# A change to a kernel

A Trainium2 kernel in raw Bass. Each change is traced through the code before it is run; then its result is given, and at the end why.

## The inputs

From the reference program:

~~~python
D_MODEL = 1024
BATCH = 1
SEQ = 1024
DEPTH = 2
N_A = DEPTH // 2
N_B = DEPTH - N_A
RET_HEADS = 4
RET_QK_DIM = D_MODEL // RET_HEADS
RET_V_DIM = 2 * D_MODEL // RET_HEADS
RET_CHUNK = 128
ROPE_BASE = 10000.0
RET_IN_WIDTH = 2 * RET_HEADS * RET_QK_DIM + 2 * RET_HEADS * RET_V_DIM
FOX_HEADS = 16
FOX_HEAD_DIM = D_MODEL // FOX_HEADS
Q_BLOCK = 128
FORGET_BIAS_CENTER = 2.0
D_FF = 4 * D_MODEL
EPS = 1e-6
MAX_POS_OFFSET = 4096
kernel_name = "yoco_retention_forgetting_attention_adaln"
_drawn_inputs = setup_inputs
def setup_inputs(seed: int = 0) -> dict:
    key = jax.random.key(seed)
    ks = jax.random.split(key, 24)
    f32 = jnp.float32
    D = D_MODEL
    def w(k, shape, fan_in, s=1.0):
        return jax.random.normal(k, shape, f32) * (s * fan_in ** -0.5)
    def gain(k, shape):
        return 1.0 + 0.02 * jax.random.normal(k, shape, f32)
    x = jax.random.normal(ks[0], (BATCH, SEQ, D), f32)
    c = jax.random.normal(ks[1], (BATCH, D), f32)
    offset = jax.random.randint(ks[2], (BATCH, 1), 0, MAX_POS_OFFSET, dtype=jnp.int32)
    positions = offset + jnp.arange(SEQ, dtype=jnp.int32)[None, :]
    return {
        "x": x,
        "c": c,
        "positions": positions,
        "norm_mix_gain": gain(ks[3], (DEPTH, D)),
        "norm_mlp_gain": gain(ks[4], (DEPTH, D)),
        "w_ada": w(ks[5], (DEPTH, D, 6 * D), D, 0.5),
        "b_ada": 0.02 * jax.random.normal(ks[6], (DEPTH, 6 * D), f32),
        "w_mlp_in": w(ks[7], (DEPTH, D, D_FF), D),
        "w_mlp_out": w(ks[8], (DEPTH, D_FF, D), D_FF),
        "ret_w_in": w(ks[9], (N_A, D, RET_IN_WIDTH), D),
        "ret_norm_gain": gain(ks[10], (N_A, RET_HEADS, RET_V_DIM)),
        "ret_w_out": w(ks[11], (N_A, RET_HEADS * RET_V_DIM, D), RET_HEADS * RET_V_DIM),
        "kv_norm_gain": gain(ks[12], (D,)),
        "kv_w_ada": w(ks[13], (D, 2 * D), D, 0.5),
        "kv_b_ada": 0.02 * jax.random.normal(ks[14], (2 * D,), f32),
        "kv_w": w(ks[15], (D, 2 * D + FOX_HEADS), D),
        "forget_bias": FORGET_BIAS_CENTER + 0.1 * jax.random.normal(ks[16], (FOX_HEADS,), f32),
        "k_norm_gain": gain(ks[17], (FOX_HEAD_DIM,)),
        "fox_w_in": w(ks[18], (N_B, D, 2 * D), D),
        "q_norm_gain": gain(ks[19], (N_B, FOX_HEAD_DIM)),
        "fox_w_out": w(ks[20], (N_B, D, D), D),
    }
def setup_inputs(seed=0):
    import zlib
    import numpy as np
    out = dict(_drawn_inputs(seed))
    spreads = {}
    factors = {'norm_mix_gain': 7.494,
     'norm_mlp_gain': 4.746,
     'ret_norm_gain': 8.0,
     'kv_norm_gain': 31.413,
     'kv_b_ada': 8.0,
     'forget_bias': 8.0,
     'k_norm_gain': 32.922,
     'q_norm_gain': 32.906}
    for name, (base, spread) in spreads.items():
        noise = np.random.default_rng([zlib.crc32(name.encode()), seed]).standard_normal(out[name].shape)
        drawn = base * np.exp(spread * noise) if base else spread * noise
        out[name] = __import__('jax').numpy.asarray(drawn.astype(out[name].dtype))
    for name, factor in factors.items():
        out[name] = (out[name] * factor).astype(out[name].dtype)
    return out
~~~

## The kernel

This version passes the check below. Parts that the changes do not touch are left out, as marked.

~~~python
from contextlib import ExitStack
import numpy as np
import concourse.bass as bass
from concourse import mybir
ALU = mybir.AluOpType
ACT = mybir.ActivationFunctionType
AX = mybir.AxisListType
F32 = mybir.dt.float32
F32R = mybir.dt.float32r
BF16 = mybir.dt.bfloat16
I32 = mybir.dt.int32
P = 128
D = 1024
S = 1024
KT = D // P
HALF = 512
# ... lines 17 to 57 left out
def build(nc, x, vec_a, vec_b, forget_bias, positions, w_ada, kv_w_ada, w_mlp_in, w_mlp_out, ret_w_in,
          ret_w_out, kv_w, fox_w_in, fox_w_out, ret_decay, out):
    with ExitStack() as ctx:
# ... lines 61 to 73 left out
        ((h_hi, h_lo), (rq, rk, rv, rg, rdec, qdec, rs, k_tok, qd), (q1, k1, q2, k2, fv, fog, row_mask), (out_stage,),
         (ada_first,), (a_bufs,), (_, xa_hi, _, xa_lo)) = region(
# ... lines 76 to 87 left out
        (z_hi, z_lo), (stage, cosT, sinT), (_, wf), (_, q2_first, k2_first), (
            _, rq_first, rk_first, rv_first), (_, sq_low) = region(
# ... lines 90 to 97 left out
        w_raw = sb("w_raw", [P, 2, 2048])
        w_hi = sb("w_hi", [P, 2, 2048], F32R)
        w_lo = sb("w_lo", [P, 2, 2048], F32R)
        (misc,), (sq_high,), (q1_first, k1_first) = region(
            20 * 1024, [("misc", [P, 5, S], F32)], [("sq_high", [P, 2, S], F32R)], [("q1_first", [P, S], F32R), ("k1_first", [P, S], F32R)])
# ... lines 103 to 122 left out
        ada_row = misc[0:1, 4, :]
# ... lines 124 to 126 left out
        t_stage = misc[:, 0:4, :].rearrange("p a (b n) -> p (a b) n", n=HALF)
        z_tail = misc[:, 0:4, :]
        ada_raw = misc[:, 0:2, :]
        ada_acc = misc[:, 2, :]
        ada_rest = misc[:, 3, :]
        y_ret = misc[:, 0:2, :].rearrange("p a (b n) -> p (a b) n", n=HALF)
        y_sq = misc[:, 2, :].rearrange("p (b n) -> p b n", n=HALF)
        z_ret = misc[:, 3, :].rearrange("p (b n) -> p b n", n=HALF)
        rstd_ret = misc[:, 4, 0:HALF]
        y_acc = misc[:, 4, HALF:S]
        probs = misc[:, 0:4, :].rearrange("p a (b n) -> p (a b) n", n=HALF)
        y_fox = misc[:, 4, :]
        fv_first = stage[:, 4, :].rearrange("p (b n) -> p b n", n=P)
        qk_hi = misc[:, 3:5, :].bitcast(F32R)
# ... lines 141 to 144 left out
        f_hi_row, f_lo_row, plus_row = (misc[0:FOX_HEADS, n, :] for n in (1, 0, 2))
# ... lines 146 to 162 left out
        def h_temp(b, pos):
            if b in (0, 3):
                return stage[:, pos % 4, 0:HALF]
            return misc[:, 2 + pos % 4 // 2, half(pos % 2)]
# ... lines 167 to 175 left out
        t_s, z_s = scratch("t_s", (7, 14, P, HALF)), scratch("z_s", (4, P, S))
# ... lines 177 to 184 left out
        hi_done, lo_done = sem("hi_done"), sem("lo_done")
# ... lines 186 to 190 left out
        xn_ready, h_hi_done, h_lo_done = sem("xn_ready"), sem("h_hi_done"), sem("h_lo_done")
# ... lines 192 to 226 left out
        t_spilled, z_spilled, t_done = sem("t_spilled"), sem("z_spilled"), sem("t_done")
        blk_a_loaded = [[sem(f"blk_a_loaded{i}_{j}") for j in range(2)] for i in range(4)]
        piece_b_loaded = [sem(f"piece_b_loaded{i}") for i in range(5)]
        sum_a_done = sem("sum_a_done")
        ring_a_hi, ring_a_lo = sem("ring_a_hi"), sem("ring_a_lo")
        ring_b_hi, ring_b_lo = sem("ring_b_hi"), sem("ring_b_lo")
# ... lines 233 to 244 left out
        def head_parts(h):
            def head(src):
                return src[h // 2, h % 2 * 64:h % 2 * 64 + 64, :]
# ... lines 248 to 270 left out
        squared = misc[:, 0:2, :]
# ... lines 272 to 276 left out
        SLABS = (8, 6)
        NS, NP = len(SLABS), 7 * len(SLABS)
        P_OF = [(b, i) for b in range(NS) for i in range(7)]
        ADDS = (((0, 0),), ((0, 0),), ((0, 1),), ((1, 1),), ((1, 0), (1, 1)), ((0, 1),), ((1, 0),))
        RING_X = 4
        ring_of, pieces_of, holder, src_of, src_holder = [], [], {}, [], {}
        for b, kh in enumerate(SLABS):
            for i in range(7):
                mine = []
                for part in range(kh // 2):
# ... lines 287 to 290 left out
                    src = 4 if e < 4 else e % 4
                    src_of.append((src, src_holder.get(src), sum(t == src for t, _, _ in src_of) + 1))
                    src_holder[src] = e
                    mine.append(e)
                pieces_of.append(mine)
        NE = len(ring_of)
        SRC_LOADS = [sum(t == src for t, _, _ in src_of) for src in range(5)]
        prod_of = {e: n for n, mine in enumerate(pieces_of) for e in mine}
        mid_of, adds_of, tile_adds, n_mid, n_add = {}, {}, {}, 0, 0
        for n, (b, i) in enumerate(P_OF):
            for e in pieces_of[n][:-1]:
                n_mid += 1
                mid_of[e] = n_mid
            for m in range(4):
                for at in ADDS[i]:
                    before = tile_adds.get((at, m), 0)
                    n_add += 1
                    adds_of.setdefault((n, m), []).append((at, before, n_add))
                    tile_adds[at, m] = n_add
        N_MID, N_ADD = n_mid, n_add
        def ring_a(t, slot):
            if slot == RING_X:
                return xa_hi[:] if t is w_hi else xa_lo[:]
            return t[:, slot // 2, slot % 2 * S:slot % 2 * S + S]
        def ring_b(t, slot):
            if slot == RING_X:
                return xb_hi[:] if t is z_hi else xb_lo[:]
# ... lines 318 to 320 left out
        A11, A12, A21, A22, S1 = range(5)
        PROD_A = (A11, A12, A11, S1, A21, A12, A22)
        SUMS = ((S1, A21, A22, ALU.add), (A21, A11, A21, ALU.subtract), (A11, S1, A11, ALU.subtract),
                (A12, A12, A11, ALU.subtract))
        SUM_OF = {3: 0, 4: 1, 2: 2, 5: 3}
        def split_done(layer, b, i):
            return layer * NE + pieces_of[b * 7 + i][-1] + 1
        def sums_done(layer, b, n, x):
            at = layer * 2 * sum(SLABS) + 2 * sum(SLABS[:b])
            return at + (3 * (SLABS[b] // 2) + x if n == 3 else 3 * x + n) + 1
        def wait_piece_free(eng, layer, e):
            n = prod_of[e]
            if e == pieces_of[n][-1]:
                eng.wait_ge(o_full, layer * 4 * NP + 4 * n + 4)
# ... lines 335 to 338 left out
        def _(sp):
# ... lines 340 to 342 left out
            def load_pair(p, slot, src, first=False):
                if not first:
                    sp.wait_ge(lo_done, p - 1)
                dst = w_raw[:, slot, :].rearrange("p (k m) -> p k m", k=src.shape[1])
                sp.dma_start(dst, src).then_inc(w_loaded[slot], 16)
            def in_pair(w, col):
                return in_w(w)[:, :, bass.ds(col, 256)]
            def out_pair(w, row, j):
                rows = w[bass.ds(row, 512), :].rearrange("(k p) n -> p k n", p=P)
                return rows[:, :, j * 512:(j + 1) * 512]
            def half_pair(w, j, col):
                return w[j * 512:(j + 1) * 512, bass.ds(col, 512)].rearrange("(k p) n -> p k n", p=P)
            def ada_load(chunk, k, w, col):
                sp.wait_ge(ada_acc_done, chunk * 8 + (k - 9))
                sp.dma_start(ada_raw[:, k % 2, :], w[k * P:(k + 1) * P, bass.ds(col, 1024)])\
                  .then_inc(ada_loaded[k % 2], 16)
            sp.wait_ge(stage_dma[5], 16)
            for n in range(2):
                sp.dma_start(ada_first[:, 4 * n:4 * n + 4, :],
                             in_w(w_ada[0])[:, 4 * n:4 * n + 4, 0:D]).then_inc(ada_first_loaded[n], 16)
            sp.wait_ge(mean_ready, 1)
            load_pair(0, 0, in_pair(ret_w_in, 0), first=True)
            for n, (k0, k1) in enumerate(ADA_PIECES):
                sp.dma_start(ada_first[:, KT + k0:KT + k1, :],
                             in_w(w_ada[0])[:, k0:k1, D:2 * D]).then_inc(ada_first_loaded[2 + n], 16)
            sp.wait_ge(a_full, KT)
            sp.wait_ge(sq_ready, 8)
            load_pair(1, 1, in_pair(ret_w_in, 256), first=True)
            def body(p, srcs, chunk, w_a, col_a):
                for j in range(2):
                    load_pair(p + (2 + j), j, srcs[j])
                    for k in range(4 * j, 4 * j + 4):
                        ada_load(chunk, k, w_a, col_a)
            with sp.Fori(0, 3) as i:
                body(i * 2 + W_QK, [in_pair(ret_w_in, i * 512 + 512 + 256 * j) for j in range(2)],
                     i + 2, w_ada[0], i * 1024 + 2048)
            body(W_V - 2, [half_pair(ret_w_in, j, 2048) for j in range(2)], 5, w_ada[0], 5120)
            with sp.Fori(0, 3) as i:
                body(i * 2 + W_V, [half_pair(ret_w_in, j, i * 512 + 2560) for j in range(2)],
                     i + 6, w_ada[1], i * 1024)
            for i, (w_a, col_a) in enumerate([(w_ada[1], 3072), (w_ada[1], 4096), (w_ada[1], 5120), (kv_w_ada, 0)]):
                body(i * 2 + W_G - 2, [in_pair(ret_w_in, i * 512 + 4096 + 256 * j) for j in range(2)],
                     i + 9, w_a, col_a)
            body(W_G + 6, [out_pair(ret_w_out, 0, j) for j in range(2)], 13, kv_w_ada, 1024)
            with sp.Fori(1, RET_HEADS) as h:
                for j in range(2):
                    load_pair(h * 2 + (W_RET + j), j, out_pair(ret_w_out, h * 512, j))
            def mlp_loads(base, layer):
                with sp.Fori(0, 8) as s:
                    for j in range(2):
                        load_pair(s * 2 + (base + j), j, in_pair(w_mlp_in[layer], s * 512 + 256 * j))
                a_end = (A_MLP0, A_MLP1)[layer] + 32
                def load_a(b, n, parts=(0, 1)):
                    kh, mh, kp = SLABS[b], n // 2, n % 2
                    row, each = (0, 16)[b] * P, kh // 2
                    src = w_mlp_out[layer][row:row + 2 * kh * P, mh * HALF:mh * HALF + HALF]
                    src = src.rearrange("(k two p) n -> two p k n", two=2, p=P)[kp]
# ... lines 400 to 452 stand in the diff
                    sp.dma_start(z_last[k], z_s[k]).then_inc(z_last_loaded, 16)
                load_pair(base + 16, 0, out_pair(w_mlp_out[layer], 28 * P, 0))
                load_pair(base + 17, 1, out_pair(w_mlp_out[layer], 28 * P, 1), first=True)
            mlp_loads(W_MLP0, 0)
            sp.dma_start(wf_raw, in_w(kv_w)[:, :, 2 * D:2 * D + FOX_HEADS]).then_inc(wf_loaded, 16)
            with sp.Fori(0, 2) as i:
                for j in range(2):
                    load_pair(i * 2 + (W_FK + j), j, in_pair(kv_w, i * 512 + 256 * j))
            with sp.Fori(0, 2) as i:
                for j in range(2):
                    load_pair(i * 2 + (W_FV + j), j, half_pair(kv_w, j, i * 512 + 1024))
            with sp.Fori(0, 4) as i:
                for j in range(2):
                    load_pair(i * 2 + (W_FQ + j), j, in_pair(fox_w_in, i * 512 + 256 * j))
            def save_max(h):
                sp.wait_ge(s_read, h * 9 + 9)
                for n in range(2):
                    row = fox_tiles(h)[2][68 + n:69 + n, :].bitcast(F32)
                    sp.dma_start(row, max_rows[8 * n:8 * n + 8, :]).then_inc(max_loaded, 16)
            for g in range(2):
                for j in range(2):
                    load_pair(g * 2 + (W_FOX + j), j, out_pair(fox_w_out, g * 512, j))
                for h in range(9) if g == 0 else range(9, FOX_HEADS):
                    if h == 0:
                        sp.wait_ge(h_part_free, 1)
                        for dst, src in head_parts(1)[:4]:
                            sp.dma_start(dst, src).then_inc(second_qk_loaded, 16)
                    save_max(h)
            mlp_loads(W_MLP1, 1)
            for t in range(8):
                if t in (5, 7):
                    sp.wait_ge(out_copied, t // 2 - 1)
                else:
                    sp.wait_ge(a_free, A_OUT + (t if t < 5 else 5) + 1)
                sp.dma_start(out[t * P:(t + 1) * P, :], out_stage[:, t, :]).then_inc(out_done, 16)
            sp.wait_ge(out_done, 16 * 8)
        @block.gpsimd
        def _(pool):
            pool.dma_start(misc[:, 3, :].bitcast(I32), positions.partition_broadcast(P)).then_inc(pos_loaded, 16)
            for t in range(3):
                pool.dma_start(xin[t], x[t * P:(t + 1) * P, :]).then_inc(stage_dma[t], 16)
            nc.gpsimd.memset(ident[:], 0.0).then_inc(const_step, 1)
            nc.gpsimd.memset(ident_b[:], 0.0).then_inc(const_step, 1)
            nc.gpsimd.memset(mask_b[:], 0.0).then_inc(const_step, 1)
            pool.wait_ge(const_step, 3)
            for m in (ident, ident_b):
                if m is ident_b:
                    for t in range(3, 8):
                        pool.dma_start(xin[t], x[t * P:(t + 1) * P, :]).then_inc(stage_dma[t], 16)
                nc.gpsimd.affine_select(out=m[:], in_=m[:], compare_op=ALU.not_equal, fill=1.0, base=0,
                                        pattern=[[-1, P]], channel_multiplier=1).then_inc(const_ready, 1)
            nc.gpsimd.affine_select(out=mask_b[:], in_=mask_b[:], compare_op=ALU.is_ge, fill=MASK, base=0,
                                    pattern=[[-1, P]], channel_multiplier=1).then_inc(const_ready, 1)
            def wait_run(waited, value):
                pool.wait_ge(const_ready, 3)
# ... lines 508 to 519 left out
            def sum_squares(a):
                for hf in range(2):
                    squares_before, sums_before = 16 * a - 8 + 8 * hf, 13 * (a - 1) + 7 * hf
                    for k in range(1, 8 - hf):
# ... lines 524 to 526 left out
                        before = squared[:, 0, half(hf)] if k == 1 else rstd[:, half(hf)]
                        nc.gpsimd.tensor_tensor(rstd[:, half(hf)], before, squared[:, k % 2, half(hf)], ALU.add)\
                            .then_inc(sq_used, 1)
            with pool.Fori(0, 4) as i:
                for j in range(4):
                    spill(j, qk_s[bass.ds(i * 4 + j, 1)].rearrange("a p n -> p (a n)"),
                          rot_done, i * 2 + (j // 2 + 1))
            with pool.Fori(0, 4) as i:
                spill_v(v_s, i, A_V, V_ORDER)
            for j in range(4):
                pool.wait_ge(stage_dma[j], E_G)
            for j in range(2):
                pool.wait_ge(stage_dma[T_SLOT + j], T_FK)
            pool.wait_ge(rot_done, 8)
            def load_decay(h, in_tile, q_tile, done):
                dec = ret_decay[bass.ds(h, 1)]
                for dst, src in ((in_tile[:, 0:P], dec[:, :, 0:P].rearrange("a p n -> p (a n)")),
                                 (in_tile[:, P:388], dec[:, :, 0:260].rearrange("a p n -> p (a n)")),
                                 (q_tile, dec[:, 0:1, 0:260].rearrange("a b n -> (a b n)").partition_broadcast(P))):
                    pool.dma_start(dst, src).then_inc(done, 16)
            load_decay(0, rdec_first, qdec_first, ret_first_loaded)
            for dst, src in ((rk_first[:], qk_s[8:10, :, 0:HALF].rearrange("a p n -> p a n")),
                             (rq_first[:], qk_s[0:2, :, 0:HALF].rearrange("a p n -> p a n")),
                             (rv_first[:], v_s[0:HALF, 0:RET_DV].rearrange("(b p) n -> p b n", p=P))):
                pool.dma_start(dst, src).then_inc(ret_first_loaded, 16)
            with pool.Fori(0, 4) as i:
                for j in range(4):
                    spill(j, g_s[bass.ds(i * 4 + j, 1)].rearrange("a p n -> p (a n)"),
                          a_free, i * 4 + (A_G + j + 1))
            pool.wait_ge(a_full, A_MLP0)
            def load_head(h):
                def tokens(src, first, hf):
                    return src[bass.ds(first, 2), :, hf * HALF:(hf + 1) * HALF].rearrange("a p n -> p a n")
                for hf in range(2):
                    cols = slice(hf * HALF, (hf + 1) * HALF)
                    pool.dma_start(rq[:, :, cols], tokens(qk_s, h * 2, hf)).then_inc(ret_loaded[hf], 16)
                    pool.dma_start(rk[:, :, cols], tokens(qk_s, h * 2 + 8, hf)).then_inc(ret_loaded[hf], 16)
                    if hf == 0:
                        load_decay(h, rdec, qdec[:], ret_loaded[0])
                    rows = v_s[cols, bass.ds(h * RET_DV, RET_DV)].rearrange("(b p) n -> p b n", p=P)
                    pool.dma_start(rv[:, 4 * hf:4 * hf + 4, :], rows).then_inc(ret_loaded[hf], 16)
            def load_gate(h):
                pool.dma_start(rg[:], g_s[bass.ds(h * VT, VT)].rearrange("a p n -> p a n"))\
                    .then_inc(ret_g_loaded, 16)
            upper = slice(HALF, S)
            for dst, src in ((rq[:, :, upper], qk_s[0:2, :, upper].rearrange("a p n -> p a n")),
                             (rk[:, :, upper], qk_s[8:10, :, upper].rearrange("a p n -> p a n")),
                             (rv[:, 4:8, :], v_s[upper, 0:RET_DV].rearrange("(b p) n -> p b n", p=P))):
                pool.dma_start(dst, src).then_inc(ret_second_loaded, 16)
            for j in range(4):
                pool.wait_ge(stage_dma[j], E_FK)
            load_gate(0)
            with pool.Fori(1, RET_HEADS) as h:
                wait_run(d_full, h * 16 - 15)
                load_head(h)
                wait_run(y_used, h * 8)
# ... lines 583 to 596 stand in the diff
            def spill_heads(hi_s, lo_s, u_base):
                with pool.Fori(0, 2) as i:
                    for j in range(4):
                        wait_run(qk_hi_done, i * 4 + (u_base + j + 1))
                        pool.dma_start(hi_s[bass.ds(i * 4 + j, 1)].rearrange("a p n -> p (a n)"),
                                       qk_hi[:, j % 2, :].bitcast(F32)).then_inc(qk_hi_saved[j % 2], 16)
                        spill(j, lo_s[bass.ds(i * 4 + j, 1)].rearrange("a p n -> p (a n)"),
                              qk_lo_done, i * 4 + (u_base + j + 1))
            spill_heads(fk_hi_s, fk_lo_s, 0)
            with pool.Fori(0, 2) as i:
                spill_v(fv_s, i, A_FV, FV_ORDER)
            pool.wait_ge(f_lo_done, 2)
            for dst, at, row in ((gate_k_s, 0, f_hi_row), (gate_k_s, 1, f_lo_row), (gate_k_s, 2, plus_row),
                                 (gate_k_s, 3, plus_row), (gate_k_s, 4, plus_row), (gate_k_s, 5, plus_row),
                                 (gate_q_s, 0, minus_row), (gate_q_s, 1, minus_row), (gate_q_s, 2, f_hi_row),
                                 (gate_q_s, 3, f_lo_row)):
                pool.dma_start(dst[:, at, :], row).then_inc(f_saved, 16)
            spill_heads(fq_hi_s, fq_lo_s, 8)
            def load_qk(h, done, first=0):
                for dst, src in head_parts(h)[first:]:
                    pool.dma_start(dst, src).then_inc(done, 16)
            def load_v(h):
                at = h % 2 * 64
                rows = fv_s.rearrange("(b p) n -> p b n", p=P)[:, :, h * 64:h * 64 + 64]
                dst, done = (fv_first, first_v_loaded) if h == 0 else (fv[:, h % 2], fox_v_loaded[h % 2])
                pool.dma_start(dst[:, :, at:at + 64], rows).then_inc(done, 16)
            def load_og(pr):
                pool.dma_start(fog[:], og_s[pr]).then_inc(og_loaded, 16)
            for j in range(4):
                pool.wait_ge(stage_dma[j], E_OG)
            for j in range(2):
                pool.wait_ge(stage_dma[T_SLOT + j], T_FQ)
                pool.wait_ge(qk_hi_saved[j], 128)
            pool.wait_ge(f_saved, 160)
            pool.wait_ge(a_full, A_FF + 1)
            pool.wait_ge(hn_done, 18)
            load_qk(0, first_qk_loaded)
            load_v(0)
            for u in range(8):
                if u == 6:
                    pool.wait_ge(h_part_free, 1)
                    load_qk(1, fox_qk_loaded[1], 4)
                spill(u % 4, og_s[u], a_free, A_OG + u + 1)
            pool.wait_ge(a_full, A_MLP1)
            for j in range(4):
                pool.wait_ge(stage_dma[j], E_OG + 32)
            load_og(0)
            load_v(1)
            load_qk(2, fox_qk_loaded[2])
            pool.wait_ge(max_loaded, 64)
            load_v(2)
            load_qk(3, fox_qk_loaded[0])
# ... lines 649 to 661 left out
        def _(act):
# ... lines 663 to 675 left out
            def root(n, src, dst, scale):
                act.wait_ge(stat_full, n)
                nc.scalar.activation(dst, src, ACT.Ln, scale=scale, bias=EPS).then_inc(var_ready, 1)
# ... lines 679 to 682 left out
            def h_high(b, pos):
                hf, k = h_item(b, pos)
                act.wait_ge(xn_ready, 16 * b + pos + 1)
# ... lines 686 to 712 left out
            def in_phase(trips, w_base, a_base, slot_base, per_body, func=ACT.Copy):
                with act.Fori(0, trips) as i:
# ... lines 715 to 745 left out
            with act.Fori(1, 4) as i:
                in_trip(i, W_QK, A_QK, E_QK, 16, ACT.Copy)
            def v_trip(i, w_base, a_base, t_base, stage_free, order, after=None):
# ... lines 749 to 751 left out
                for n, t in enumerate(order):
# ... lines 753 to 758 left out
            with act.Fori(0, 4) as i:
# ... lines 760 to 762 left out
            def ret_head(h, first=False):
# ... lines 764 to 780 left out
                def root(hf):
                    sums = bank[7 if hf else 4]
                    act.wait_ge(yvar_full, h * 2 + (hf + 1))
                    nc.scalar.activation(rstd_ret, sums, ACT.Ln, scale=float(D // RET_DV), bias=EPS)\
# ... lines 785 to 817 left out
            with act.Fori(1, RET_HEADS - 1) as h:
# ... lines 819 to 822 left out
            def mlp(layer, w_base, a_base, ready_base, z_base):
# ... lines 824 to 837 left out
                with act.Fori(0, 7) as s:
                    slice_(s)
                def high(e):
                    n = prod_of[e]
                    b, i = P_OF[n]
                    x = pieces_of[n].index(e)
                    cols = slice(x * S, x * S + S)
                    slot, before = ring_of[e]
                    if before is not None:
                        wait_piece_free(act, layer, before)
                    elif slot == RING_X:
                        act.wait_ge(ring_a_lo, split_done(layer, 0, 4))
                    if i in SUM_OF:
                        act.wait_ge(sum_a_done, sums_done(layer, b, SUM_OF[i], x))
                    else:
                        for each in range(2):
                            if each == 0 or (x + 1) * 2 > SLABS[b] // 2:
# ... lines 855 to 857 left out
                    src, _, nth = src_of[e]
                    act.wait_ge(piece_b_loaded[src], 16 * (layer * SRC_LOADS[src] + nth))
                    nc.scalar.activation(ring_b(z_hi, slot), misc[:, src, :], ACT.Copy).then_inc(ring_b_hi, 1)
# ... lines 861 to 866 left out
                for e in range(2, NE):
# ... lines 868 to 920 left out
            nc.scalar.activation(misc[0:FOX_HEADS, 0, :], pair[A_FF % 2][0:FOX_HEADS, :], ACT.Identity,
                                 bias=f_bias[:, 0:1])
            nc.scalar.activation(misc[32:32 + FOX_HEADS, 0, :], pair[A_FF % 2][32:32 + FOX_HEADS, :], ACT.Copy)\
# ... lines 924 to 936 left out
            nc.scalar.activation(misc[0:FOX_HEADS, 1, :], misc[0:FOX_HEADS, 1, :], ACT.Exp, scale=-1.0)\
              .then_inc(f_exp, 1)
            act.wait_ge(f_exp, 1)
            nc.scalar.activation(misc[0:FOX_HEADS, 1, :], misc[0:FOX_HEADS, 1, :], ACT.Ln, bias=1.0)\
              .then_inc(f_ln, 1)
            act.wait_ge(f_cum, 1)
            nc.scalar.activation(f_hi_row.bitcast(F32R), misc[0:FOX_HEADS, 0, :], ACT.Copy).then_inc(f_hi_done, 1)
# ... lines 944 to 954 left out
            def inverse_sum(h, n):
                sums = slice(64 - 64 * (h % 2), 128 - 64 * (h % 2))
# ... lines 957 to 960 left out
                nc.scalar.activation(log_sum[sums, n, :], bank[6 + n][sums, :], ACT.Ln).then_inc(log_done, 1)
                act.wait_ge(log_done, v + 1)
                nc.scalar.activation(log_sum[sums, n, :], log_sum[sums, n, :], ACT.Exp, scale=-1.0).then_inc(inv_done, 1)
# ... lines 964 to 990 left out
        def _(dve):
# ... lines 992 to 1015 left out
            def ada_columns(chunk, src=ada_ps):
                dve.wait_ge(ada_ps_done, chunk + 1)
                cols = bass.ds(chunk * 8, 8)
                TT(ada[:, cols], src[:, 0:8], bias_a[:, cols], ALU.add).then_inc(ada_read, 1)
# ... lines 1020 to 1023 left out
            def scaled(b, pos):
                hf, k = h_item(b, pos)
                STT(out=h_temp(b, pos), in0=xT[:, k, half(hf)], scalar=mod[:, b, k:k + 1], in1=rstd[:, half(hf)],
                    op0=ALU.mult, op1=ALU.mult).then_inc(xn_ready, 1)
# ... lines 1028 to 1056 left out
            posf, turns = misc[:, 4, :], misc[:, 3, :]
            angle = sinT[:]
            chain(nc.vector.tensor_copy(posf, misc[:, 3, :].bitcast(I32)))
# ... lines 1060 to 1071 left out
            for n, (k, _) in enumerate(ADA_PIECES[ROW_PIECES:]):
# ... lines 1073 to 1108 left out
            def qk_trip(i, before=None):
                for j in range(4):
                    if j % 2 == 0:
                        prep(i * 2 + (W_QK + j // 2 + 1), (j // 2 + 1) % 2)
                    if before and j == 0:
                        before()
# ... lines 1115 to 1120 left out
            qk_trip(1, before=lambda: ada_columns(2))
            with dve.Fori(2, 4) as i:
# ... lines 1123 to 1125 left out
            with dve.Fori(0, 4) as i:
# ... lines 1127 to 1131 left out
            with dve.Fori(0, 4) as i:
# ... lines 1133 to 1177 left out
            def ret_head(h, add, first=False):
# ... lines 1179 to 1188 left out
                def q_decay(c):
                    if c == 2 and first:
                        dve.wait_ge(ret_second_loaded, 48)
                    elif c == 2:
# ... lines 1193 to 1219 left out
                def add_squares(hf, v):
# ... lines 1221 to 1223 left out
                    before = y_sq[:, 0, :] if v == 1 else y_acc
                    TT(y_acc, before, y_sq[:, v % 2, :], ALU.add).then_inc(ysq_added, 1)
# ... lines 1226 to 1266 left out
            with dve.Fori(1, RET_HEADS - 1) as h:
# ... lines 1268 to 1272 left out
            def mlp(layer, w_base, a_base, z_base, ready_base, gate):
                def square(s, j, out):
                    dve.wait_ge(a_free, s * 4 + (a_base + j + 1))
                    src = relu_out[:, j % 2, :]
                    if len(out.shape) == 3:
                        src = src.rearrange("p (b n) -> p b n", n=HALF)
                    TT(out, src, src, ALU.mult).then_inc(z_ready, 1)
                def block_sums(i):
                    at = i * 4 + layer * 56
                    dve.wait_ge(z_ready, i * 2 + (ready_base + 2))
                    for n, (out, x, y) in enumerate(((3, 7, 0), (4, 5, 7), (2, 5, 3), (6, 1, 2))):
# ... lines 1284 to 1286 left out
                def slice_(s, fin=False):
                    for j in range(4):
                        if j == 0:
                            prep(s * 2 + (w_base + 1), 1)
                        if j == 2 and not fin:
                            prep(s * 2 + (w_base + 2), 0)
                        if fin:
                            if j == 0:
                                dve.wait_ge(t_spilled, layer * 224 + 224)
                            square(s, j, z_tail[:, j, :])
                            if j == 2:
                                low(0)
                                low(1)
                            continue
                        if j % 2 == 0:
                            dve.wait_ge(t_spilled, s * 32 + (layer * 224 + 8 * j))
                        square(s, j, t_stage[:, 1:6:4, :] if j % 2 else t_stage[:, 0:8:7, :])
                        if j % 2:
                            block_sums(s * 2 + j // 2)
                with dve.Fori(0, 7) as s:
                    slice_(s)
                def low(e):
                    n = prod_of[e]
                    b, i = P_OF[n]
                    x = pieces_of[n].index(e)
                    slot, cols = ring_of[e][0], slice(x * S, x * S + S)
                    dve.wait_ge(ring_a_hi, layer * NE + e + 1)
                    TT(ring_a(w_lo, slot), blk_a[PROD_A[i]][:, cols], ring_a(w_hi, slot).bitcast(F32),
                       ALU.subtract).then_inc(ring_a_lo, 1)
                    dve.wait_ge(ring_b_hi, layer * NE + e + 1)
                    TT(ring_b(z_lo, slot), misc[:, src_of[e][0], :], ring_b(z_hi, slot).bitcast(F32),
                       ALU.subtract).then_inc(ring_b_lo, 1)
                def sums(b, n, x):
                    out, p, q, op = SUMS[n]
                    for m in (A21, A22) if (n, x) == (0, 0) else ():
                        for each in range(2):
                            dve.wait_ge(blk_a_loaded[m][each], layer * 32 + b * 16 + 16)
                    if n:
                        dve.wait_ge(sum_a_done, sums_done(layer, b, {1: 0, 2: 1, 3: 2}[n], x))
                    cols = slice(x * S, x * S + S)
                    TT(blk_a[out][:, cols], blk_a[p][:, cols], blk_a[q][:, cols], op).then_inc(sum_a_done, 1)
                def add_product(n):
                    at = (n + 1) % 2 * 4
                    for m in range(4):
                        dve.wait_ge(o_full, layer * 4 * NP + 4 * n + m + 1)
                        for (mh, th), before, _ in adds_of[n, m]:
                            if before:
                                dve.wait_ge(o_read, layer * N_ADD + before)
                            f = 4 * mh + m
                            x_half = xT[:, f, half(th)]
                            STT(out=x_half, in0=bank[at + m], scalar=ada[:, gate + f:gate + f + 1],
                                in1=x_half, op0=ALU.mult, op1=ALU.add).then_inc(o_read, 1)
                def z_low(k):
                    dve.wait_ge(z_hi_done, z_base + k + 1)
# ... lines 1341 to 1355 stand in the diff
                for k in range(4):
                    if k == 3:
                        add_product(NP - 1)
                    z_low(k)
                prep(w_base + 17, 1)
                dve.wait_ge(o_read, layer * N_ADD + N_ADD)
            mlp(0, W_MLP0, A_MLP0, Z_MLP0, Z_MLP0, ADA0 + 40)
            next_input(2, 2, 0, D_FOX, ADA0 + 40, RING_MLP, W_FK, ADAKV + 8, KV_G)
            def head_norms(trips, w_base, a_base, u_base, gain_at, tiles_free, between=None):
                def apply(u, j):
                    dve.wait_ge(hrstd_done, u + (j + 1))
                    STT(out=stage[:, j, :], in0=stage[:, j, :], scalar=vec[:, gain_at:gain_at + 1],
                        in1=stage[:, T_SLOT + j % 2, :], op0=ALU.mult, op1=ALU.mult).then_inc(hn_done, 1)
                def low(u, j):
                    dve.wait_ge(qk_hi_done, u + (j + 1))
                    TT(stage[:, j, :], stage[:, j, :], qk_hi[:, j % 2, :].bitcast(F32), ALU.subtract)\
                        .then_inc(qk_lo_done, 1)
                def split_squares(u, j):
                    dve.wait_ge(hsq_ready, u + (j + 1))
                    nc.vector.tensor_copy(sq_high[:, j % 2, :], stage[:, T_SLOT + j % 2, :]).then_inc(hsq_high_done, 1)
                    dve.wait_ge(hsq_high_done, u + (j + 1))
                    TT(sq_low[:, j % 2, :], stage[:, T_SLOT + j % 2, :], sq_high[:, j % 2, :].bitcast(F32),
                       ALU.subtract).then_inc(hsq_low_done, 1)
                for i in range(trips):
                    u = i * 4 + u_base
                    prep(i * 2 + (w_base + 1), 1)
                    if i and between:
                        between()
                    dve.wait_ge(*tiles_free)
                    split_squares(u, 0)
                    split_squares(u, 1)
                    prep(i * 2 + (w_base + 2), 0)
                    apply(u, 0)
                    apply(u, 1)
                    split_squares(u, 2)
                    low(u, 0)
                    low(u, 1)
                    split_squares(u, 3)
                    apply(u, 2)
                    apply(u, 3)
                    low(u, 2)
                    low(u, 3)
            H16 = FOX_HEADS
            def forget_weights_low():
                nc.vector.memset(wf[:].bitcast(F32), 0.0).then_inc(wf_zero, 1)
                dve.wait_ge(wf_hi_done, 1)
                dve.wait_ge(wf_loaded, 16)
                TT(wf[:, :, 32:32 + H16], wf_raw, wf[:, :, 0:H16].bitcast(F32), ALU.subtract).then_inc(wf_lo_done, 1)
            head_norms(2, W_FK, A_FK, 0, KG, (stat_full, 5), forget_weights_low)
            for n in range(1, 5):
                prep(W_FV + n, n % 2)
            for j in range(4):
# ... lines 1408 to 1410 left out
            f_val, f_soft, f_one = (misc[0:H16, n, :] for n in (0, 1, 2))
            dve.wait_ge(a_free, A_FF + 1)
            chain(TT(f_val, f_val, misc[32:32 + H16, 0, :], ALU.add))
# ... lines 1414 to 1444 left out
            def y_gate(h, n):
                cols = slice(HALF * n, HALF * (n + 1))
                mine, sums = (slice(64 * p, 64 * p + 64) for p in (h % 2, 1 - h % 2))
# ... lines 1448 to 1451 left out
                TT(y_fox[mine, cols], bank[6 + n][mine, :], log_sum[sums, n, :], ALU.mult).then_inc(y_read, 1)
# ... lines 1453 to 1521 left out
        def _(pe):
            MM = nc.tensor.matmul
            def split_product(outs, hi, lo, b_hi, b_lo, k, last_k, begin, end, first_k=0):
                first, last = k == first_k, k == last_k
                for hf in range(2):
                    cols = slice(hf * HALF, (hf + 1) * HALF)
                    m = MM(outs[hf], hi, b_hi[:, k, cols], start=first, stop=False)
                    if begin is not None and hf == 0:
# ... lines 1530 to 1613 left out
            for n, (k0, k1) in enumerate(ADA_PIECES[:ROW_PIECES]):
# ... lines 1615 to 1630 left out
            def v_unit(i, w_base, a_base, order, between=None, upper_free=None):
                for slot in range(2):
                    pe.wait_ge(lo_done, i * 2 + (w_base + slot + 1))
                    for n, t in enumerate(order):
# ... lines 1635 to 1675 left out
            def in_body(i, w_base, a_base, after=None, b=None, between=None, half_way=None):
                if b is not None:
# ... lines 1678 to 1693 left out
            with pe.Fori(2, 4) as i:
                in_body(i, W_QK, A_QK, b=0)
                ada_sums(i + 2)
            with pe.Fori(0, 4) as i:
# ... lines 1698 to 1700 left out
            with pe.Fori(0, 4) as i:
                in_body(i, W_G, A_G)
                ada_sums(i + 10)
            def ret_head(h, after=None, first=False):
                def of(c):
                    return (rq_first, rk_first, rv_first) if first and c < 2 else (rq, rk, rv)
                def turn(c):
                    if c == 0 and first:
                        pe.wait_ge(ret_first_loaded, 96)
                    elif c == 0:
# ... lines 1711 to 1721 left out
                def score(c):
# ... lines 1723 to 1728 left out
                    elif c == 2:
                        pe.wait_ge(ret_loaded[1], h * 48)
                    q, k, _ = of(c)
# ... lines 1732 to 1736 left out
                def state(c):
# ... lines 1738 to 1740 left out
                    elif c == 0:
# ... lines 1742 to 1803 left out
            with pe.Fori(1, RET_HEADS - 1) as h:
                ret_head(h)
            ret_head(RET_HEADS - 1, sums_after(1))
            def mlp(layer, w_base, a_base, d_base, z_base, b, between, after):
# ... lines 1808 to 1815 left out
                def product(n):
                    i, at = P_OF[n][1], (n + 1) % 2 * 4
                    for e in pieces_of[n]:
                        slot = ring_of[e][0]
                        pe.wait_ge(ring_a_lo, layer * NE + e + 1)
                        pe.wait_ge(ring_b_lo, layer * NE + e + 1)
                        for k in range(2):
                            first = e == pieces_of[n][0] and k == 0
                            last = e == pieces_of[n][-1] and k == 1
                            cols = slice(k * HALF, k * HALF + HALF)
                            for m in range(4):
# ... lines 1827 to 1838 left out
                                elif k == 1 and m == 3:
# ... lines 1840 to 1842 left out
                with pe.Fori(1, 8) as s:
                    slice_(s)
                pe.wait_ge(d_free, d_base + 1)
                for n in range(NP):
# ... lines 1847 to 1853 left out
                pe.wait_ge(o_read, layer * N_ADD + adds_of[NP - 2, 3][-1][2])
# ... lines 1855 to 1874 left out
            for k in range(KT):
                for hf in range(2):
                    for h in (h_hi, h_lo):
                        m = MM(bank[2 * (A_FF % 2) + hf], wf[:, k, :], h[:, k, half(hf)], start=k == 0 and h is h_hi,
                               stop=k == KT - 1 and h is h_lo)
            m.then_inc(a_full, 1)
            sums_of_last_two(4)
            with pe.Fori(0, 2) as i:
# ... lines 1883 to 1885 left out
            def score_tile(h, t):
# ... lines 1887 to 1891 left out
                elif t == 0:
# ... lines 1893 to 1928 left out
            def values(h, n):
# ... lines 1930 to 1935 left out
                elif n == 0:
# ... lines 1937 to 2043 left out
~~~

## The check

Each version is built for the chip and then run in the instruction-level simulator with its race detector on. The run must end, and the outputs must be finite and agree with the reference within bounds. A version can fail by a data race, a semaphore race, a deadlock, NaN or inf, wrong values, a read of memory that it has not written, or a refusal by the build. The simulator fills memory that was never written with NaN and refuses most reads of bytes that still belong to an earlier tile. The race detector takes semaphore waits and drains, with what follows from them, as order. Queue order serves between TensorE's matmuls and transposes, except in the row-tile case below; on another engine it does not order a compute instruction's write after an earlier compute instruction's read, whatever the distance. It also counts as data races, when nothing orders them, two engines on one PSUM bank and 32-partition quadrant, reads included; two matmuls from different row tiles of one tiling mode into one bank and quadrant; and two Pool instructions in which different Q7 cores both read or both write the same 16 partitions, the cores being counted from each operand's start partition. A wait on an engine's compute instruction covers its earlier compute instructions. Most reads of SBUF or PSUM bytes last written under another tensor's name are refused, padding included.

## Change 1, to the kernel above

~~~diff
--- before.py
+++ after.py
@@ -400,53 +400,25 @@
                     for x in parts:
                         dst = blk_a[n][:, x * each * HALF:(x + 1) * each * HALF].rearrange("p (k n) -> p k n", n=HALF)
                         sp.dma_start(dst, src[:, x * each:x * each + each, :]).then_inc(blk_a_loaded[n][x], 16)
-                def load_b(e):
-                    n = prod_of[e]
-                    b, i = P_OF[n]
-                    src, before, _ = src_of[e]
-                    first = (0, 8)[b] + 2 * pieces_of[n].index(e)
-                    if before is not None:
-                        sp.wait_ge(ring_b_lo, layer * NE + before + 1)
-                    sp.dma_start(misc[:, src, :].rearrange("p (k n) -> p k n", n=HALF),
-                                 t_s[i, first:first + 2].rearrange("k p n -> p k n")).then_inc(piece_b_loaded[src], 16)
-                sp.wait_ge(xn_ready, 16 * (1, 4)[layer] + 16)
-                sp.wait_ge(t_spilled, layer * 224 + 128)
-                load_b(0)
                 sp.wait_ge(lo_done, base + 15)
                 load_a(0, A11, (0,))
-                load_b(1)
                 sp.wait_ge(lo_done, base + 16)
                 load_a(0, A11, (1,))
-                load_b(2)
                 sp.wait_ge(a_full, a_end)
                 load_a(0, A12, (0,))
-                load_b(3)
                 load_a(0, A21)
                 load_a(0, A22)
                 load_a(0, A12, (1,))
-                sp.wait_ge(t_spilled, layer * 224 + 224)
+                sp.wait_ge(sum_a_done, sums_done(layer, 0, 3, SLABS[0] // 2 - 1))
+                sp.wait_ge(ring_a_lo, split_done(layer, 0, 2))
+                load_a(1, A11)
+                sp.wait_ge(ring_a_lo, split_done(layer, 0, 4))
+                load_a(1, A21)
+                sp.wait_ge(ring_a_lo, split_done(layer, 0, 5))
+                load_a(1, A12)
+                sp.wait_ge(ring_a_lo, split_done(layer, 0, 6))
+                load_a(1, A22)
                 sp.wait_ge(z_spilled, layer * 64 + 64)
-                load_b(4)
-                load_b(5)
-                for n in range(1, NP):
-                    b, i = P_OF[n]
-                    for e in pieces_of[n]:
-                        if e >= 6:
-                            load_b(e)
-                    if b:
-                        continue
-                    if i == 3:
-                        sp.wait_ge(sum_a_done, sums_done(layer, b, 3, SLABS[b] // 2 - 1))
-                        sp.wait_ge(ring_a_lo, split_done(layer, b, 2))
-                        load_a(1, A11)
-                    if i == 5:
-                        sp.wait_ge(ring_a_lo, split_done(layer, b, 4))
-                        load_a(1, A21)
-                    if i == 6:
-                        sp.wait_ge(ring_a_lo, split_done(layer, b, 5))
-                        load_a(1, A12)
-                        sp.wait_ge(ring_a_lo, split_done(layer, b, 6))
-                        load_a(1, A22)
                 sp.wait_ge(ring_a_lo, split_done(layer, 1, 3))
                 sp.wait_ge(o_full, layer * 4 * NP + 4 * 8)
                 for k in range(4):
@@ -583,14 +555,34 @@
                 load_gate(h)
             def mlp(layer):
                 ready = (Z_MLP0, ZR_MLP1)[layer]
-                with pool.Fori(0, 14) as i:
+                def load_b(e):
+                    n = prod_of[e]
+                    b, i = P_OF[n]
+                    src, before, _ = src_of[e]
+                    first = (0, 8)[b] + 2 * pieces_of[n].index(e)
+                    if before is not None:
+                        pool.wait_ge(ring_b_lo, layer * NE + before + 1)
+                    pool.dma_start(misc[:, src, :].rearrange("p (k n) -> p k n", n=HALF),
+                                 t_s[i, first:first + 2].rearrange("k p n -> p k n")).then_inc(piece_b_loaded[src], 16)
+                def spill_t(i):
                     pool.wait_ge(const_ready, 3)
                     pool.wait_ge(t_done, i * 4 + (layer * 56 + 4))
                     pool.dma_start(t_s[:, bass.ds(i, 1)].rearrange("t a p n -> p t (a n)"), t_stage[:, 0:7, :])\
                         .then_inc(t_spilled, 16)
+                with pool.Fori(0, 14) as i:
+                    spill_t(i)
+                pool.wait_ge(t_spilled, layer * 224 + 224)
+                load_b(0)
+                load_b(1)
                 for k in range(4):
                     pool.wait_ge(z_ready, ready + 28 + k + 1)
                     pool.dma_start(z_s[k], z_tail[:, k, :]).then_inc(z_spilled, 16)
+                    if k == 2:
+                        load_b(2)
+                load_b(3)
+                pool.wait_ge(z_spilled, layer * 64 + 64)
+                for e in range(4, NE):
+                    load_b(e)
             sum_squares(1)
             mlp(0)
             sum_squares(2)
@@ -1341,15 +1333,19 @@
                     TT(z_lo[:, k, :], z_last[k], z_hi[:, k, :].bitcast(F32), ALU.subtract).then_inc(z_lo_done, 1)
                 slice_(7, fin=True)
                 for n, (b, i) in enumerate(P_OF):
-                    for e in pieces_of[n]:
-                        if e >= 2:
+                    for x, e in enumerate(pieces_of[n]):
+                        if i == 2:
+                            for k in range(3):
+                                sums(b, k, x)
+                            if x:
+                                low(e - 1)
+                        elif e >= 2:
                             low(e)
+                    if i == 2:
+                        low(pieces_of[n][-1])
                     if n:
                         add_product(n - 1)
-                    if i == 1:
-                        for x in range(SLABS[b] // 2):
-                            for k in range(3):
-                                sums(b, k, x)
+                    if i == 3:
                         for x in range(SLABS[b] // 2):
                             sums(b, 3, x)
                 prep(w_base + 16, 0)
~~~

### Trace

**1. The diff in order.**
- SP, `mlp_loads`: `load_b` and all its calls go. With it go the waits `xn_ready`, `t_spilled` +128, `t_spilled` +224, and each `ring_b_lo` wait inside `load_b`. The four `load_a(1, …)` calls become straight code. `z_spilled`, `split_done(layer, 1, 3)` and `o_full` +32 stay ahead of the `z_last` loads.
- Pool, `mlp`: it gains `load_b` (DMA from `t_s` to `misc[:, src, :]`, incrementing `piece_b_loaded`), a `t_spilled` wait, a `z_spilled` wait, and the interleaving with the four z spills.
- DVE, `mlp`: `sums` 0..2 move from i=1 to i=2, interleaved with `low`. `sums` 3 moves from i=1 to the end of i=3.

**2. Numbers.** SLABS (8, 6) give 4 and 3 pieces per product. Slab 0 has e = 0..27, slab 1 has e = 28..48, and NE = 49. Slab 1 by i: i=0 is 28..30, i=1 is 31..33, i=2 is 34..36, i=3 is 37..39, i=5 is 43..45, i=6 is 46..48. `src` is 4 for e<4, else e%4.

**3. Does Pool block itself?** `load_b(0)` has no `before`. `load_b(1)` waits for `ring_b_lo` 1, which is `low(0)`, issued on DVE after `square` j=2 of the last slice. The printed part of that path needs `t_spilled` 224, already full, and never `z_spilled`. `load_b(2)` needs `low(1)`, which needs `high(1)` and `load_b(1)`, already issued. Spill k=3 needs `square` j=3, which follows `low(1)`. `load_b(3)` needs `low(2)`, fed by `load_b(2)`. No cycle appears. The exact ACT position of `high(0)` and `high(1)` is left out.

**4. Does `load_b` overwrite live bytes of `misc`?** Slot 4: the dropped `xn_ready` wait is on DVE increments. `t_spilled` 224 follows `t_done` 56, made by later DVE instructions, so those are covered. Slots 0..3 hold `z_tail` and `t_stage`; `load_b(4)` comes after `pool.wait_ge(z_spilled, layer * 64 + 64)`, and 4 × 16 = 64. Middle trip e=8: src 0, `before` 4, wait `ring_b_lo` 5. `low` waits for `ring_b_hi`, so the ACT read is over too. Last trip e=48: src 0, `before` 44, wait 45. Each wait closes its reuse.

**5. Semaphore of the moved loads.** Two loads on one `piece_b_loaded[src]` are never in flight together, since `before` has been consumed. Counts are 4 for src 4, 12 for src 0 and 11 for src 1..3, as `SRC_LOADS` computes. The Trainium skill's DMA page says a DMA's data has landed only at the full 16; the ACT wait is 16·nth, so this holds. A plain DMA from Pool between SBUF and DRAM is legal.

**6. `sums` order in slab 0.** At i=2, x=0, DVE runs sums 0, 1, 2, giving `sum_a_done` 1, 2, 3. At x=1 it runs three more, then `low(8)`; at x=3 `low(10)`, and afterwards `low(11)`. `sums` 3 gives 13..16. The formula in `sums_done` (3x+n+1, then 12+x+1) agrees. `high(8)` needs count 3, already made, so no deadlock arises.

**7. Does sum 2 overwrite A11 under the reads of `low(0..3)`?** DVE queue order would not cover this write after read. `add_product(0)` waits for `o_full` 4, whose product consumed `ring_a_lo` 4. Sum 2 still follows it. Closed.

**8. Does sum 3 overwrite A12 under `low(4..7)`?** Sum 3 waits for `sum_a_done` from sum 2, an instruction after `low(7)`, and that wait covers earlier DVE reads. Its result is first used at i=5, after i=3. Closed.

**9. Slab 1 `load_a` calls.** A11's reload waits for `sum_a_done` 16 and `ring_a_lo` 12, covering sum 3's read and the i=2 splits. A21 waits for the i=4 splits, A12 for i=5, A22 for i=6. All readers are covered.

**10. First slab's `load_a` after the removals.** A11 keeps `lo_done` base+15 and base+16; the others keep `a_full` a_end. The removed `ring_b_lo` 1..3 waits concern the misc loads. The allocation of `blk_a` is left out, yet A11's halves wait for exactly what frees `w_raw` slots 0 and 1. They are issued before the MLP input matmuls finish, when h is still read. One block is 2·4·512 = 4096 floats, which is exactly `w_raw` [P, 2, 2048]. A11 is therefore very probably `w_raw`.

**11. What now guards the tail of SP?** After the `z_last` loads come `load_pair(base + 16, 0, …)` and `load_pair(base + 17, 1, …, first=True)`, both writing `w_raw`. The first waits only for `lo_done` base+15, long met; the second has no wait. Formerly SP had issued `load_b(48)` before this point, so `ring_b_lo` 45 was reached. That covered every DVE instruction before `low(44)`. Now the strongest guards are `ring_a_lo` 40 (`low(39)`) and `o_full` 32.

**12. Who still reads A11 after `low(39)`?** On DVE, iteration b=1, i=3 runs low 37, 38, 39, then `add_product(9)` (waits up to `o_full` 40), then `sums(1, 3, x)` for x = 0..2. SUMS[3] is `(A12, A12, A11, subtract)`, so it reads A11 columns 0..3071. SP may pass `ring_a_lo` 40 as soon as `low(39)` completes. The two `load_pair` DMAs then write `w_raw` columns 0..2047 and 2048..4095. No SP wait names `sum_a_done` of slab 1. The old DVE order placed this read at i=1, before `low(34)`, where `ring_a_lo` 40 alone would have covered it. Both moves together remove the order.

**13. Remaining places.** `z_last` is loaded at the same earlier moment. Its storage and the ring's use of slot X are left out, so nothing is concluded there. `prep(w_base + 16, 0)` follows all sums and does not hold the loads back. Pool's later `sum_squares(2)` merely starts later.

**14. Weighing.** No deadlock or semaphore fault was found. The fault is the SP write of `w_raw` against DVE's `sums(1, 3, x)` read of A11, unordered in layer 0 already. It rests on the inference that A11 is `w_raw`, which the waits and sizes support strongly. Wrong values could follow, but the race detector should report the missing order first.

Verdict before the run: it fails with a data race (chance of passing: 8 in 100).

### Result

The version failed with a data race.

~~~text
RaceCondition: Single-core race (core 0)
READ(w_raw) without proper synchronization with prior op WRITE(w_raw) that updates w_loaded0 to 400, but this READ only waited on w_loaded0 >= 384. The prior op is SDMA packets on HWDGE queue of SP (qSPDynamicHW) engines 0,1,2,3,4,5,6,7,8,9,10,11,12,13,14,15 (#175 on engine 0).
Prior Instruction I-467 :  SP DMACopy wait:S[lo_done]>=47 out=[dt.float32@w_raw_set:[[4096, 128], [512, 4], [1, 512]]] in=[dt.float32@w_mlp_out_set+3670016:[[1024, 128], [131072, 4], [1, 512]]] queue=qSPDynamicHW mode=Copy oob_is_err=True cce_op=AluOpType.bypass single_packet=False ant_dge_precooked=True  update:S[w_loaded0]+=16
Current Instruction I-5911 : DVE TensorTensor wait:S[sum_a_done]>=19 out=[dt.float32@a_bufs_set+4096:[[16384, 128], [1, 1024]]] in=[dt.float32@a_bufs_set+4096:[[16384, 128], [1, 1024]], dt.float32@w_raw_set:[[4096, 128], [1, 1024]]] op=AluOpType.subtract  update:S[sum_a_done]++1
~~~

## Trying a fix

Steps 11 and 12 found it. I-467 is `load_pair(base + 16, 0, …)`, whose `lo_done` 47 is base+15 and whose load brings `w_loaded0` to 400; I-5911 is sum 3 of slab 1, x=0, waiting for `sum_a_done` 19. SP must wait for that slab's last sum, count 28.

~~~diff
--- before.py
+++ after.py
@@ -421,4 +421,5 @@
                 sp.wait_ge(z_spilled, layer * 64 + 64)
                 sp.wait_ge(ring_a_lo, split_done(layer, 1, 3))
+                sp.wait_ge(sum_a_done, sums_done(layer, 1, 3, SLABS[1] // 2 - 1))
                 sp.wait_ge(o_full, layer * 4 * NP + 4 * 8)
                 for k in range(4):
~~~

The wait is for layer·28 + 28, the last of the slab's three sums, so both `w_raw` loads follow every A11 read in either layer. Those sums need `o_full` 40 but no `z_last` load, so no cycle arises. Standing before the `z_last` loads, it orders them later too. The risk is a second fault hidden by the first, in storage left out such as `wf_raw` or ring slot X. Chance of passing: 85 in 100.

The patched version passed the check.

The pass confirms that one wait at count 28 orders both `w_raw` loads after the sums. The patch cures the fault in the simulator; it was not run on a chip. Standing ahead of the `z_last` loads, it adds more order than this fault needs and gives up their overlap with the last slab-1 sums. The moved loads and sums stay. The forecast's worry about `wf_raw` and slot X guessed at left-out storage.

## Why change 1 failed

The deciding rule is in the stated check: a DMA write and an engine's read of the same bytes need an order from semaphore waits or drains. Before the change SP's `load_b(48)` waited for `ring_b_lo` 45, and the sum stood at i=1, ahead of `low(34)`, so either place ordered the read first. A chip would be harmed too (not run): the engines are synchronised only through semaphores, as the Trainium skill's architecture page says, so new weights can replace A11 before the subtraction reads it.

The trace in hindsight. The verdict before the run was right, and so was the forecast. Steps 10 to 12 decided it and hold. Step 10 inferred a left-out allocation from waits and size; the message's operand settles that. The message names only the slot 0 load with x=0; the slot 1 load against x=2 is likely the same fault, not shown by a run. Steps 3 and 13 left the ACT order and the `z_last` storage open. The patched version passes with the same ACT order, which settles that for the check only. It issues the `z_last` loads later, so its pass does not settle whether their earlier moment was safe.

To carry over. When loads with their waits leave a queue and a read on another engine moves later, recheck every write that stays on that queue: list the last reader of its buffer on each engine, aliases included, and find an order that remains from each such reader to the write.
